# A change to a kernel

A Trainium2 kernel in Tile. Each change is traced through the code before it is run; then its result is given, and at the end why.

## The inputs

From the reference program:

~~~python
D_MODEL = 2048
BATCH = 1
SEQ = 256
DEPTH = 1
GRID_W = 64
D_MIX = D_MODEL
NH_A = 4
DH_A = D_MIX // 2 // NH_A
W_A = NH_A * DH_A
NH_B = 8
DH_B = (D_MIX - W_A) // NH_B
W_B = NH_B * DH_B
CHUNK = 64
WIN_ROWS_MAX = 8
WIN_COLS = 16
D_FF = ((8 * D_MODEL // 3 + 255) // 256) * 256
CONV_W = 3
N_MOD = 6
N_GATES = 4 * NH_A
IN_SIZES = (W_A, W_A, W_A, W_A, N_GATES, W_B, W_B, W_B)
IN_COLS = sum(IN_SIZES)
IN_SPLITS = tuple(int(s) for s in np.cumsum(IN_SIZES)[:-1])
EPS = 1e-6
DEPTH_2 = 2
N_MIXERS = 2
N_A = (DEPTH_2 + N_MIXERS - 1) // N_MIXERS
N_B = DEPTH_2 // N_MIXERS
NORM_EPS = 1e-6
SGU_BLOCK = 128
SGU_WIDTH = 2 * D_MODEL
SGU_GROUPS = 16
SGU_GROUP_DIM = SGU_WIDTH // SGU_GROUPS
MLA_HEADS = 16
Q_LORA_RANK = 448
KV_LORA_RANK = 512
QK_NOPE_DIM = 128
QK_ROPE_DIM = 64
V_HEAD_DIM = 128
MLA_WIDTH = MLA_HEADS * V_HEAD_DIM
ROPE_THETA = 10000.0
Q_BLOCK = 128
_drawn_inputs = setup_inputs
def setup_inputs(seed=0):
    out = dict(first_inputs(seed))
    for name, value in second_inputs(seed + 1).items():
        if name != "x":
            out[name + "_2"] = value
    return out
def setup_inputs(seed=0):
    import zlib
    import numpy as np
    out = dict(_drawn_inputs(seed))
    spreads = {}
    factors = {'g_norm1': 8.0,
     'g_head_a': 8.0,
     'rpb': 8.0,
     'g_norm2': 8.0,
     'conv_b': 8.0,
     'ada_b_2': 3.246,
     'post_g_2': 2.752,
     'sgu_norm_g_2': 6.012,
     'sgu_b_s_2': 5.077,
     'mla_q_norm_g_2': 8.0,
     'mla_kv_norm_g_2': 3.817}
    for name, (base, spread) in spreads.items():
        noise = np.random.default_rng([zlib.crc32(name.encode()), seed]).standard_normal(out[name].shape)
        drawn = base * np.exp(spread * noise) if base else spread * noise
        out[name] = __import__('jax').numpy.asarray(drawn.astype(out[name].dtype))
    for name, factor in factors.items():
        out[name] = (out[name] * factor).astype(out[name].dtype)
    return out
~~~

## The kernel

This version passes the check below. Parts that the changes do not touch are left out, as marked.

~~~python
import itertools
from contextlib import ExitStack
import numpy as np
import concourse.bass as bass
import concourse.tile as tile
from concourse import mybir
from concourse._compat import with_exitstack
F32 = mybir.dt.float32
F32R = mybir.dt.float32r
AF = mybir.ActivationFunctionType
ALU = mybir.AluOpType
AX = mybir.AxisListType
PSUM = bass.MemoryType.PSUM
P = 128
S = 256
NB = 2
D = 2048
KD = D // P
DFF = 5632
KF = DFF // P
NCOL = 1024
KSUB = 2
UNITS = ((0, 1), (1, 1)) + tuple((k, 2) for k in range(2, 16, 2))
CHUNKS = ((0, 1), (1, 1), (2, 2), (4, 2), (6, 4), (10, 6))
LOOK = 2
DIRECT = 10
PIN = True
FILL = 0.0
DELAY = 1
AHEAD = 3
QUICK = 0
HELD = 3
SPLITTERS = ("EngineType.DVE", "EngineType.Activation")
MORE = 1
ZB = 4
ZFROM = 2
ZSTEPS = 2
EXACT = lambda i, gi: i // 2 % 4 == 0
EPS = 1e-6
EXP_SET = "natural_log_exp_and_others"
C_ID, C_UP, C_LO, C_WIN, C_COS, C_SIN, C_REV, C_ALL = 0, 128, 256, 384, 448, 512, 576, 704
class Pinned:
    def __init__(self, tc, engine, state):
        self.tc, self.engine, self.state = tc, engine, state
    def __getattr__(self, name):
        f = getattr(self.engine, name)
        def call(*args, **kw):
            traced = self.tc.nc.cur_bb.bb.instructions
            n = len(traced)
            r = f(*args, **kw)
            if self.state["on"]:
                last = self.state["last"]
                for i in traced[n:]:
# ... lines 54 to 56 left out
                    if key in last:
                        self.tc.add_manual_dep(i, last[key], ORDER, reason="order")
# ... lines 59 to 62 left out
ORDER = mybir.DependencyInfo(mybir.DependencyClass.NoSync, mybir.DependencyReason.DATA)
def constants():
# ... lines 65 to 73 left out
    c[:, C_WIN:C_WIN + 64] = np.tile(np.where(inside, 0.0, 1e30), (2, 1))
# ... lines 75 to 81 left out
def net(ctx: ExitStack, tc: tile.TileContext, I, out: bass.AP, until=None):
    nc = tc.nc
    pin = {"on": False, "after": False, "engines": None, "last": {}}
    V, A, T, SY, G = (Pinned(tc, e, pin) for e in (nc.vector, nc.scalar, nc.tensor, nc.sync, nc.gpsimd))
    def pinned(on, after=False, engines=None):
        pin.update(on=on, after=after, engines=engines)
    def pool(name, bufs=1, stack=ctx, **kw):
        return stack.enter_context(tc.tile_pool(name=name, bufs=bufs, **kw))
# ... lines 90 to 93 left out
    def mm_bank():
        return ps.tile([P, 512], F32, tag="mm", name="mm", bufs=4)
    def at_bank():
        return ps.tile([P, 512], F32, tag="at", name="at", bufs=2)
    def ms_bank():
        return ps.tile([P, 512], F32, tag="ms", name="ms", bufs=2)
    def small(n, tag, bufs=4):
        return sm.tile([P, n], F32, tag=tag, name=tag, bufs=bufs)
    st_pool = [None]
    def stage8():
        return st_pool[0].tile([P, NB, NCOL], F32, tag="b8", name="b8", bufs=1)
    def stage4():
        return st_pool[0].tile([P, NB, 512], F32, tag="b4", name="b4", bufs=2)
    def quarter(j, shape, name, dt=F32):
        return keep.tile(shape, dt, tag=f"q{j}", name=name, bufs=1)
    def w512(tag="w512", bufs=4):
        return sm.tile([P, 512], F32, tag=tag, name=tag, bufs=bufs)
    s1 = ctx.enter_context(ExitStack())
    s1m = pool("s1m", stack=s1)
    f8 = st_pool[0] = pool("f8", stack=s1)
    def slot(tag, shape, name, dt=F32):
        return f8.tile(shape, dt, tag=tag, name=name, bufs=1)
    A.preload_act_table_set(EXP_SET)
    cst = keep.tile([P, C_ALL], F32, name="cst")
    vecT = keep.tile([P, 352 + 32], F32, name="vecT")
    x = keep.tile([P, NB, D], F32, name="x")
    ones = keep.tile([P, P], F32, name="ones")
    mhalf = keep.tile([P, 8], F32, name="mhalf")
    adaT = keep.tile([P, 12, KD], F32, name="adaT")
    biasT = keep.tile([P, 12, KD], F32, name="biasT")
    cond = keep.tile([P, 2 * KD], F32, name="cond")
    mods = keep.tile([P, 5, KD], F32, name="mods")
    ident = cst[:, C_ID:C_ID + P]
    flip = cst[:, C_REV:C_REV + P]
    ones_r = keep.tile([P, P], F32R, name="ones_r")
    V.memset(ones, 1.0)
    V.tensor_copy(ones_r, ones)
    V.memset(mhalf, -0.5)
    rows = slot("f0", [P, 16, P], "rows")
    brows = rows[0:96, 4:6]
    G.memset(rows[:, 0:4], 0.0)
    SY.dma_start(out=rows[0:16, 3, :], in_=I["c"].rearrange("o (k p) -> (o k) p", p=P))
    SY.dma_start(out=rows[16:32, 3, :], in_=I["c_2"].rearrange("o (k p) -> (o k) p", p=P))
    SY.dma_start(out=cst, in_=I["cst"])
    def fm(name, row0, blk, n, width=P, src=None):
        src = I[name] if src is None else src
        SY.dma_start(out=rows[row0:row0 + n, blk, 0:width], in_=src)
    flat = lambda n, p=P: I[n].rearrange("o (k p) -> (o k) p", p=p)
    def load_first():
        SY.dma_start(out=brows[:, 0, :], in_=flat("b_ada"))
        fm("g_norm1", 0, 0, 16, src=flat("g_norm1"))
        fm("g_norm2", 16, 0, 16, src=flat("g_norm2"))
        fm("pre_g_2", 32, 0, 32, src=flat("pre_g_2"))
        fm("g_head_a", 64, 0, 8, src=flat("g_head_a"))
    def load_second():
        SY.dma_start(out=brows[:, 1, :], in_=flat("ada_b_2"))
        cw = I["conv_w"][0].rearrange("j (k p) -> (j k) p", p=P)
        fm("cw", 0, 1, 128, src=cw[0:128])
        fm("cw", 0, 2, 4, src=cw[128:132])
        fm("cb", 4, 2, 44, src=flat("conv_b"))
    def load_third():
        fm("pg", 48, 2, 32, src=flat("post_g_2"))
        fm("ng", 80, 2, 16, src=I["sgu_b_s_2"][0])
        fm("kv", 96, 2, 4, src=flat("mla_kv_norm_g_2"))
        fm("qn", 100, 2, 4, width=112, src=flat("mla_q_norm_g_2", 112))
    def transpose_first():
        pt = ms_bank()
        T.transpose(pt[:, 0:96], brows[:, 0, :], ident[0:96, 0:96])
        T.transpose(pt[:, 96:168], rows[0:72, 0, :], ident[0:72, 0:72])
        V.tensor_copy(biasT[:, 0:6, :].rearrange("p s k -> p (s k)"), pt[:, 0:96])
        V.tensor_copy(vecT[:, 0:72], pt[:, 96:168])
    def transpose_rest():
        pt = ms_bank()
        T.transpose(pt[:, 0:96], brows[:, 1, :], ident[0:96, 0:96])
        T.transpose(pt[:, 96:224], rows[:, 1, :], ident)
        T.transpose(pt[:, 224:328], rows[0:104, 2, :], ident[0:104, 0:104])
        V.tensor_copy(biasT[:, 6:12, :].rearrange("p s k -> p (s k)"), pt[:, 0:96])
        V.tensor_copy(vecT[:, 112:344], pt[:, 96:328])
    def vec(r0, n, blk=0):
        base = (0, 112, 240)[blk] + r0
        return vecT[:, base:base + n]
    pc = ms_bank()
    T.transpose(pc[:, 0:32], rows[0:32, 3, :], ident[0:32, 0:32])
    cT = small(32, "s32")
    V.tensor_copy(cT, pc[:, 0:32])
    e32 = small(32, "s32")
    A.activation(e32, cT, AF.Exp, scale=-1.0)
    V.tensor_scalar(out=e32, in0=e32, scalar1=1.0, scalar2=None, op0=ALU.add)
    V.reciprocal(e32, e32)
    V.tensor_mul(cond, cT, e32)
    def raw_tile():
        return wp.tile([P, KSUB * NCOL], F32, tag="raw", name="raw", bufs=4)
    ada_sets = [("w_ada", 0, j, 0) for j in range(6)] + [("ada_w_2", l, j, 16) for l in range(2) for j in range(3)]
    def ada_products(sets, c0, width, new_raw):
        wn, l, j, k0 = ada_sets[sets[0]]
        ns = len(sets)
        acc = wp.tile([P, NCOL], F32, tag="acc", name="acc", bufs=2)[:, 0:ns * width]
        kpp = KSUB * NCOL // (ns * width)
        src = I[wn][l, :, j * D:(j + ns) * D].rearrange("(k p) (s n) -> p k s n", p=P, s=ns)[:, :, :, c0:c0 + width]
        for kp in range(KD // kpp):
            raw = new_raw()
            for s in range(ns):
                SY.dma_start(out=raw.rearrange("p (k s n) -> p k s n", k=kpp, s=ns)[:, :, s],
                             in_=src[:, kp * kpp:(kp + 1) * kpp, s])
            for k in range(kpp):
                kb = kp * kpp + k
                cs = cond[:, k0 + kb:k0 + kb + 1]
                rk = raw[:, k * ns * width:(k + 1) * ns * width]
                if kb == 0:
                    V.tensor_scalar(out=acc, in0=rk, scalar1=cs, scalar2=None, op0=ALU.mult)
                else:
                    V.scalar_tensor_tensor(out=acc, in0=rk, scalar=cs, in1=acc, op0=ALU.mult, op1=ALU.add)
                if kb < KD - 1:
                    yield "load" if k == kpp - 1 else "product"
        return acc
    def ada_fold(acc):
        pf = ms_bank()
        nb = acc.shape[1] // P
        for b in range(nb):
            T.matmul(pf[:, b:b + 1], lhsT=acc[:, b * P:(b + 1) * P], rhs=ones[:, 0:1], start=True, stop=True)
        return pf[:, 0:nb]
    def ada_store(pf, sets, c0):
        ns, s0 = len(sets), sets[0]
        nb = pf.shape[1] // ns
        cs = slice(c0 // P, c0 // P + nb)
        V.tensor_tensor(out=adaT[:, s0:s0 + ns, cs], in0=pf.rearrange("p (s n) -> p s n", s=ns),
                        in1=biasT[:, s0:s0 + ns, cs], op=ALU.add)
    def ada_unit(si, c0):
        steps = ada_products([si], c0, NCOL, raw_tile)
        while True:
            try:
                if next(steps) == "load":
                    yield
            except StopIteration as done:
                ada_store(ada_fold(done.value), [si], c0)
                yield
                return
    def ada_gen():
        for si in range(2, len(ada_sets)):
            for half in range(2):
                yield from ada_unit(si, half * NCOL)
    ada = ada_gen()
    ada_state = {"done": 0, "credit": 0.0}
    def ada_step():
        try:
            next(ada)
            ada_state["done"] += 1
        except StopIteration:
            pass
    def ada_until(nsets):
        while ada_state["done"] < (nsets - 2) * 16:
            ada_step()
    def stage(total, rate, first=5.0, last=7.0):
        ada_state.update(rate=rate, at=0.0, first=first, last=total - last, credit=0.0)
    def tick(amount):
        ada_state["at"] += amount
        if ada_state["first"] <= ada_state["at"] <= ada_state["last"]:
            ada_state["credit"] += amount * ada_state["rate"]
            while ada_state["credit"] >= 1.0:
                ada_state["credit"] -= 1.0
                ada_step()
    def per_load(nn):
        return 4 if nn <= 512 else 2
    def load_piece(W, ks, i, m, n0, nn):
        r0, pr = ks[i]
        raw = raw_tile()[0:pr, 0:m * nn]
        SY.dma_start(out=raw.rearrange("p (k n) -> p k n", k=m),
                     in_=W[r0:r0 + m * pr, n0:n0 + nn].rearrange("(k p) n -> p k n", p=pr))
        return raw
    more = {"pool": None, "bufs": 0}
    turns = itertools.count()
    def split(src):
        pr, n = src.shape
        turn = next(turns) % (3 + more["bufs"])
        pl, tg, bufs = (wp, "", 3) if turn < 3 else (more["pool"], "x", more["bufs"])
        hi = pl.tile([P, NCOL], F32R, tag="hi" + tg, name="hi", bufs=bufs)[0:pr, 0:n]
        lo = pl.tile([P, NCOL], F32R, tag="lo" + tg, name="lo", bufs=bufs)[0:pr, 0:n]
        A.copy(hi, src)
        V.tensor_tensor(out=lo, in0=src, in1=hi.bitcast(F32), op=ALU.subtract)
        return hi, lo
    def products(hi, lo, kb0, acts, nn, nb, banks, first, last, toks=range(NB)):
        pr = hi.shape[0]
        for b in toks:
            bs = slice(b * P, (b + 1) * P)
            for k, (xh, xl) in enumerate(acts):
                for w, a, st, sp in ((hi, xh, kb0 + k == first, False), (lo, xh, False, False),
                                     (hi, xl, False, kb0 + k == last)):
                    for c in range(nn // nb):
                        T.matmul(banks[b][c][:, 0:nb], lhsT=a[0:pr, bs], rhs=w[:, k * nn + c * nb:k * nn + (c + 1) * nb],
                                 start=st, stop=sp)
    def products_direct(w, kb0, acts, nn, nb, banks, first, last):
        pr = w.shape[0]
        for b in range(NB):
            for k, a in enumerate(acts):
                for c in range(nn // nb):
                    T.matmul(banks[b][c][:, 0:nb], lhsT=a[0:pr, b * P:(b + 1) * P],
                             rhs=w[:, k * nn + c * nb:k * nn + (c + 1) * nb], start=kb0 + k == first, stop=kb0 + k == last)
    def new_banks(nn, nb):
        return [[mm_bank() for _ in range(nn // nb)] for _ in range(NB)]
    def side_banks():
        return [[at_bank()] for _ in range(NB)]
    def stream_steps(W, ks, groups, lhs, evac, exact=None, opens=False, closes=None):
        last = len(ks) - 1
        for gi, (n0, nn, nb) in enumerate(groups):
# ... lines 298 to 335 left out
            yield
    def stream(*args, **kw):
        for _ in stream_steps(*args, **kw):
            pass
    def kblocks(rows_, p=P):
        return [(i * p, p) for i in range(rows_ // p)]
    def cgroups(c0, n, width=512, nb=512):
        return [(c0 + i * width, width, nb) for i in range(n // width)]
    def split_lhs(spool, srcT, order=None, pair=None):
        have = {}
        def get(i, gi):
            if i % 2 == 0:
                kb = order[i] if order else i
                if pair is None:
                    h = spool.tile([P, 2, S], F32R, tag="sh", name="sh", bufs=3)
                    l = spool.tile([P, 2, S], F32R, tag="sl", name="sl", bufs=3)
# ... lines 352 to 360 left out
    def row_bc(cols, dst):
        n = cols.shape[1]
        ch = sm.tile([P, 2, n], F32R, tag="ch", name="ch", bufs=2)
        V.tensor_copy(ch[:, 0], cols)
        V.tensor_tensor(out=ch[:, 1], in0=cols, in1=ch[:, 0].bitcast(F32), op=ALU.subtract)
        for c in range(0, n, 4):
            pt = ms_bank()
            for part in range(2):
                dg = sm.tile([P, 512], F32R, tag="w512", name="dg", bufs=4)
# ... lines 370 to 374 left out
    def row_load(src, n0, n, dst):
        SY.dma_start(out=dst, in_=bass.AP(tensor=src.tensor, offset=n0, ap=[[0, P], [1, n]]))
    def rsqrt_mean(dst, sums, n, width):
        V.tensor_scalar(out=dst, in0=sums, scalar1=1.0 / n, scalar2=EPS, op0=ALU.mult, op1=ALU.add)
        G.tensor_tensor(out=dst, in0=dst, in1=mhalf[:, 0:width], op=ALU.pow)
    def ssq_acc(src, acc):
        j = w512("junk", 1)
        A.activation(j[:, 0:src.shape[-1]], src, AF.Square, accum_out=acc)
    def fold(parts):
        s = small(1, "s1", 8)
        V.tensor_reduce(out=s, in_=parts, axis=AX.X, op=ALU.add)
        return s
    def rsqrt_of(parts, t):
        r = small(1, "rt", 8)
        rsqrt_mean(r, fold(parts[:, t * 4:t * 4 + 4]), D, 1)
        return r
    H = [[None, None], [None, None]]
    def new_half(f):
        for part in range(2):
            H[part][f] = quarter(2 * part + f, [P, 8, S], "h", F32R)
    def h_part(part, kb, n=1):
        return H[part][kb // 8][:, kb % 8:kb % 8 + n, :]
    def h_scaled(k0, rs):
        xs = sm.tile([P, NB, 512], F32, tag="xs", name="xs", bufs=2)
        for t, r in rs.items():
            V.tensor_scalar(out=xs[:, t, :], in0=x[:, t, k0 * P:(k0 + 4) * P], scalar1=r, scalar2=None, op0=ALU.mult)
        return xs
    def h_store(kb, n, ts, pt, a, b):
        w = len(ts) * P
        ht = w512()
        for k in range(n):
            A.activation(ht[:, k * w:(k + 1) * w], pt[:, k * w:(k + 1) * w], AF.Identity,
                         scale=a[:, kb + k:kb + k + 1], bias=b[:, kb + k:kb + k + 1])
        h3 = ht.rearrange("p (k s) -> p k s", k=n)
        c = slice(ts[0] * P, (ts[-1] + 1) * P)
        hh, hl = h_part(0, kb, n)[:, :, c], h_part(1, kb, n)[:, :, c]
        V.tensor_copy(hh, h3)
        V.tensor_tensor(out=hl, in0=h3, in1=hh.bitcast(F32), op=ALU.subtract)
    def h_first(t, r, a, b):
        if t == 0:
            new_half(0)
        for k0 in range(0, KD // 2, 4):
            xs = h_scaled(k0, {t: r})
            pt = ms_bank()
            for k in range(4):
                T.transpose(pt[:, k * P:(k + 1) * P], xs[:, t, k * P:(k + 1) * P], ident)
            pinned(t == 0 and k0 == 0, engines=SPLITTERS)
            h_store(k0, 4, (t,), pt, a, b)
            pinned(False)
    def h_second(rs, a, b):
        new_half(1)
        for k0 in range(KD // 2, KD, 4):
            xs = h_scaled(k0, dict(enumerate(rs)))
            for k in range(0, 4, 2):
                h_store(k0 + k, 2, range(NB), transpose_pair(xs, k * P), a, b)
    def scale_plus_one(dst, sc, g):
        V.scalar_tensor_tensor(out=dst, in0=sc, scalar=1.0, in1=g, op0=ALU.add, op1=ALU.mult)
    def evac_tm(banks, dst, nb=512, scale=None):
        for t in range(NB):
            for c, bk in enumerate(banks[t]):
                d = dst[:, t, c * nb:(c + 1) * nb]
                if scale is not None:
                    A.mul(d, bk[:, 0:nb], scale)
                elif c % 2:
                    V.tensor_copy(d, bk[:, 0:nb])
                else:
                    A.copy(d, bk[:, 0:nb])
    def transpose_pair(src, col, width=P, perm=None):
        pt = ms_bank()
        for k in range(2):
            for t in range(NB):
                T.transpose(pt[0:width, k * S + t * P:][:, :P], src[:, t, col + k * width:][:, :width], perm or ident)
        return pt
    def finish(t):
        with ExitStack():
            for b in range(NB):
                SY.dma_start(out=out[0, b * P:(b + 1) * P, :], in_=t[:, b, :])
    raws = [0]
    def head_raw():
        raws[0] += 1
        return slot(f"h{raws[0] % 3}", [P, KSUB * NCOL], "hraw")
    hf = slot("h3", [P, 8, S], "hf")
    for f in range(2):
        new_half(f)
    r1 = small(2, "r1", 1)
    def load_x():
        for t in range(NB):
            SY.dma_start(out=x[:, t, :], in_=I["x"][0, t * P:(t + 1) * P, :])
        load_first()
    def square_x():
        parts = small(8, "ssq")
        for t in range(NB):
            for c in range(4):
                ssq_acc(x[:, t, c * 512:(c + 1) * 512], parts[:, t * 4 + c:t * 4 + c + 1])
        s2_ = small(2, "s2")
        V.tensor_reduce(out=s2_, in_=parts.rearrange("p (t c) -> p t c", t=NB), axis=AX.X, op=ALU.add)
        rsqrt_mean(r1, s2_, D, 2)
    def unit_cost(ui):
        return 16 * (0.1 + UNITS[ui][1] * 0.27)
    accs = {}
    def unit_products(ui):
        k0, kn = UNITS[ui]
        accs[ui] = yield from ada_products([0, 1], k0 * P, kn * P, head_raw)
    def unit_scaled(ui):
        k0, kn = UNITS[ui]
        xs = sm.tile([P, NB, 256], F32, tag="xs", name="xs", bufs=2)
        for t in range(NB):
            V.tensor_scalar(out=xs[:, t, 0:kn * P], in0=x[:, t, k0 * P:(k0 + kn) * P], scalar1=r1[:, t:t + 1],
                            scalar2=None, op0=ALU.mult)
        return xs
    def unit_folds(ui, xs):
        k0, kn = UNITS[ui]
        pf = ada_fold(accs.pop(ui))
        pt = ms_bank()
        for k in range(kn):
            for t in range(NB):
                T.transpose(pt[:, k * S + t * P:][:, :P], xs[:, t, k * P:(k + 1) * P], ident)
        return pf, pt
    def unit_modulates(ui, pf, pt):
        k0, kn = UNITS[ui]
        qs = slice(k0, k0 + kn)
        ada_store(pf, [0, 1], k0 * P)
        scale_plus_one(mods[:, 0, qs], adaT[:, 1, qs], vec(0, 16)[:, qs])
        h3 = hf[:, k0 % 8:k0 % 8 + kn, :] if k0 < DIRECT else w512().rearrange("p (k s) -> p k s", k=2)[:, 0:kn]
        for k in range(kn):
            A.activation(h3[:, k, :], pt[:, k * S:(k + 1) * S], AF.Identity,
                         scale=mods[:, 0, k0 + k:k0 + k + 1], bias=adaT[:, 0, k0 + k:k0 + k + 1])
        A.copy(h_part(0, k0, kn), h3)
        return h3
    def unit_ends(ui, h3):
        k0, kn = UNITS[ui]
        V.tensor_tensor(out=h_part(1, k0, kn), in0=h3, in1=h_part(0, k0, kn).bitcast(F32), op=ALU.subtract)
    W = I["w_in"][0]
    env = {}
    SLOTS = {"vb": "f0", "va": "f0", "qaT": "f1", "kaT": "h0", "catA": "h0", "catB": "h1", "kbT": "h2", "hA": "h2",
             "qbT": "h3"}
    def fm_tile(name):
        if name not in env:
            env[name] = slot(SLOTS[name], [P, 8, S], name)
        return env[name]
    def tm_tile(name):
        return slot(SLOTS[name], [P, NB, NCOL], name)
    def lhs_h(i, gi):
        return h_part(0, i)[:, 0], h_part(1, i)[:, 0]
    def to_fm(st, name, first, n, scale=None, perm=None):
        dstT = fm_tile(name)
        for k in range(0, n, 2):
            pt = transpose_pair(st, k * P, perm=perm)
            dst = dstT[:, first + k:first + k + 2, :].rearrange("p k s -> p (k s)")
            if scale is not None:
                A.mul(dst, pt, scale)
            else:
                (A.copy if k % 4 else V.tensor_copy)(dst, pt)
    def evac_fm(name, first=0):
        def go(gi, n0, banks):
            st = stage4()
            evac_tm(banks, st)
            to_fm(st, name, first + 4 * gi, 4)
        return go
    QS_B = -P ** -0.5
    pinned(PIN)
    first = unit_products(0)
    while next(first) != "load":
        pass
    next(first)
    load_x()
    for _ in first:
        pass
    square_x()
    transpose_first()
    second = unit_products(1)
    for _ in range(AHEAD):
        next(second)
    xs0 = unit_scaled(0)
    scaled = {1: unit_scaled(1)}
    unit_ends(0, unit_modulates(0, *unit_folds(0, xs0)))
    kb_s = [stage4(), stage4()]
    qk_s = slot("f1", [P, 2, NB, 512], "qk")
    qb_s, ka_s = qk_s[:, 0], qk_s[:, 1]
    vb_s = []
    def vb_tile():
        if not vb_s:
            vb_s.append(tm_tile("vb"))
        return vb_s[0]
    def kb_done():
        for c in range(2):
            to_fm(kb_s[c], "kbT", 4 * c, 4)
    sets = {"A": [(5136, NCOL, lambda c: kb_s[c], kb_done),
                  (4624, 512, lambda c: qb_s, lambda: to_fm(qb_s, "qbT", 4, 4, QS_B, flip))],
            "B": [(6160, NCOL, lambda c: vb_tile()[:, :, c * 512:(c + 1) * 512], lambda: None),
                  (1024, 512, lambda c: ka_s, lambda: to_fm(ka_s, "kaT", 0, 4))]}
    slots = []
    for ci, (k0, kn) in enumerate(CHUNKS):
        for turn, s_ in enumerate("BA" if ci % 2 else "AB"):
            opens = turn == 1 or ci == 0
            closes = turn == 0 or ci == len(CHUNKS) - 1
            for g, (n0, nn, dst, done) in enumerate(sets[s_]):
                per, u = per_load(nn), per_load(nn) // KSUB
                for i in range(k0, k0 + kn, per):
                    m = min(per, k0 + kn - i)
                    for kk in range(0, m, u):
                        ku = min(u, m - kk)
                        slots.append(dict(g=(s_, g), n0=n0, nn=nn, dst=dst, done=done, i=i, m=m, kk=kk, ku=ku,
                                          first=k0 if opens else -1, last=k0 + kn - 1 if closes else -1,
                                          opens=opens and i + kk == k0, closes=closes and i + kk + ku == k0 + kn,
                                          final=ci == len(CHUNKS) - 1, cost=ku * nn / NCOL))
    raw_of, hl_of, banks_of, parked = {}, {}, {}, set()
    def convert(j):
        if j < len(slots):
            s = slots[j]
            if s["kk"] == 0:
                raw_of[s["g"]] = load_piece(W, kblocks(D), s["i"], s["m"], s["n0"], s["nn"])
            src = raw_of[s["g"]][:, s["kk"] * s["nn"]:(s["kk"] + s["ku"]) * s["nn"]]
            hl_of[j] = src if s["i"] < DIRECT else split(src)
    def park(s):
        for t in range(NB):
            for c, bk in enumerate(banks_of[s["g"]][t]):
                d = s["dst"](c)[:, t, :]
                if s["g"] in parked:
                    V.tensor_tensor(out=d, in0=d, in1=bk, op=ALU.add)
                else:
                    A.copy(d, bk)
        parked.add(s["g"])
        if s["final"]:
            s["done"]()
    due = [min(j for j, s in enumerate(slots) if s["i"] + s["kk"] + s["ku"] > k0) - 3 for k0, _ in UNITS]
    started, current, tails, spent = 2, (1, second), [], AHEAD * unit_cost(1) / 16
    for j in range(LOOK):
        convert(j)
    load_second()
    load_third()
    for j, s in enumerate(slots):
        def finish_tails():
            for tail in tails:
                ui, stage_, v = tail
                if stage_ == 1:
                    tail[1:] = [2, unit_modulates(ui, *v)]
                elif stage_ == 2:
                    unit_ends(ui, v)
                    tail[1:] = [3, None]
                    if ui == 1:
                        transpose_rest()
        pace = 0.0
        for u in range(1, len(UNITS)):
            todo = sum(unit_cost(q) for q in range(1, u + 1)) - spent
            room = sum(q["cost"] for q in slots[j:max(due[u], j) + 1])
            pace = max(pace, todo / room)
        direct = s["i"] < DIRECT
        busy_ = (0.0 if direct else 1.2 * s["cost"]) + (2.5 * s["cost"] if j and slots[j - 1]["closes"] else 0) + 0.6 * len(tails)
        budget = max(pace * s["cost"], FILL * (s["cost"] * (5.8 if direct else 4.4) - busy_)) - 0.05
        ended = []
        todo_ = [lambda: convert(j + LOOK), finish_tails]
        while budget > 0 and (started < len(UNITS) or current):
            if current is None:
                current = (started, unit_products(started))
                scaled[started] = unit_scaled(started)
                started += 1
            ui, steps = current
            if next(steps, "end") == "end":
                ended.append(ui)
                current = None
            if todo_:
                todo_.pop(0)()
            budget -= unit_cost(ui) / 16
            spent += unit_cost(ui) / 16
        for f in todo_:
            f()
        tails = [t for t in tails if t[1] < 3]
        if s["opens"]:
            banks_of[s["g"]] = side_banks() if s["g"][1] else new_banks(s["nn"], 512)
        kb = s["i"] + s["kk"]
# ... lines 646 to 649 left out
        else:
            products(*w, kb, [lhs_h(kb + k, 0) for k in range(s["ku"])], *ends)
        for ui in ended:
            if ui < len(UNITS) - QUICK:
                tails.append([ui, -DELAY, None])
            else:
                unit_ends(ui, unit_modulates(ui, *unit_folds(ui, scaled.pop(ui))))
        for tail in tails:
            if tail[1] == 0:
                tail[1:] = [1, unit_folds(tail[0], scaled.pop(tail[0]))]
            elif tail[1] < 0:
                tail[1] += 1
        if s["closes"]:
            if s["final"] and s["g"][0] == "B":
                pinned(True, engines=("EngineType.SP",))
            park(s)
    pinned(False)
    vb = vb_tile()
    stage(48, 1.07, 1.0, 2.0)
    rpb = I["rpb"]
    kbT, qbT, catB = env["kbT"], env["qbT"], fm_tile("catB")
    def neighbours(h):
        pinned(h >= 4, True)
        bt = s1m.tile([P, 6, 64], F32, tag="w256", name="bt", bufs=3)
        for half in range(2):
            SY.dma_start(out=bt[half * 64:half * 64 + 64],
                         in_=bass.AP(tensor=rpb.tensor, offset=(h * 15 + 5 - half) * 31 - 48,
                                     ap=[[1, 64], [31, 6], [1, 64]]))
        V.tensor_tensor(out=bt, in0=cst[:, C_WIN:C_WIN + 64].unsqueeze(1).to_broadcast([P, 6, 64]), in1=bt,
                        op=ALU.subtract)
        pinned(False)
        sc = at_bank()
        for b in range(NB):
            T.matmul(sc[:, b * S:(b + 1) * S], lhsT=qbT[:, h, b * P:(b + 1) * P], rhs=kbT[:, h, :], start=True, stop=True)
        sb = w512()
        mx = small(2, "mx")
        sr = small(2, "sr")
        for b in range(NB):
            bs = slice(b * S, (b + 1) * S)
            V.tensor_tensor_reduce(out=sb[:, bs], in0=sc[:, bs],
                                   in1=bt[:, 2 - 2 * b:6 - 2 * b, :].rearrange("p a c -> p (a c)"),
                                   scale=1.0, scalar=3e38, op0=ALU.add, op1=ALU.min, accum_out=mx[:, b:b + 1])
            A.activation(sb[:, bs], sb[:, bs], AF.Exp, scale=-1.0, bias=mx[:, b:b + 1], accum_out=sr[:, b:b + 1])
        V.reciprocal(sr, sr)
        pp = at_bank()
        for b in range(NB):
            bs = slice(b * S, (b + 1) * S)
            V.tensor_scalar(out=sb[:, bs], in0=sb[:, bs], scalar1=sr[:, b:b + 1], scalar2=None, op0=ALU.mult)
            for s in range(NB):
                T.transpose(pp[:, s * S + b * P:][:, :P], sb[:, b * S + s * P:][:, :P], flip)
        pT = w512()
        A.copy(pT, pp)
        po = at_bank()
        for s in range(NB):
            T.matmul(po[:, 0:S], lhsT=vb[:, s, h * P:(h + 1) * P], rhs=pT[:, s * S:(s + 1) * S],
                     start=s == 0, stop=s == 1)
        V.tensor_copy(catB[:, h, :], po[:, 0:S])
    for h in range(4, 8):
        neighbours(h)
    bg = keep.tile([P, 16], F32, name="bg")
    gt = keep.tile([P, NB, 4, 4], F32, name="gt")
    SY.dma_start(out=bg, in_=bass.AP(tensor=I["b_gates"].tensor, offset=0, ap=[[0, P], [1, 16]]))
    def evac_gates(gi, n0, banks):
# ... lines 713 to 722 left out
        if gi == 1:
            to_fm(st, "qbT", 0, 4, QS_B, flip)
    stream(W, kblocks(D), cgroups(4096, 528, 264, 264), lhs_h, evac_gates)
    def gate_prep():
        f = gt[:, :, 1::2, :]
        li = gt[:, :, 0::2, :]
        sh = lambda t: t.rearrange("p (t d h) -> p t d h", t=NB, d=2)
        lf = keep.tile([P, 16], F32, name="lf")
        bc = keep.tile([P, 16], F32, name="bc")
        gs = keep.tile([P, 16], F32, name="gs")
        em = keep.tile([P, 16], F32, name="em")
        a = small(16, "s16")
        V.scalar_tensor_tensor(out=sh(a), in0=f, scalar=-1.0, in1=f, op0=ALU.mult, op1=ALU.max)
        A.activation(a, a, AF.Exp, scale=-1.0)
        A.activation(a, a, AF.Ln, bias=1.0)
        V.scalar_tensor_tensor(out=sh(lf), in0=f, scalar=0.0, in1=sh(a), op0=ALU.min, op1=ALU.subtract)
        up, lo = cst[:, C_UP:C_UP + P], cst[:, C_LO:C_LO + P]
        pb = ms_bank()
        col = lambda t, d: slice((t * 2 + d) * 4, (t * 2 + d) * 4 + 4)
        T.matmul(pb[:, col(0, 0)], lhsT=up, rhs=lf[:, col(0, 0)], start=True, stop=True)
        T.matmul(pb[:, col(1, 0)], lhsT=ones, rhs=lf[:, col(0, 0)], start=True, stop=False)
# ... lines 744 to 753 left out
        ncm = s1m.tile([4, 2, S], F32, name="ncm")
        pt = ms_bank()
        for d in range(2):
            cur = sm.tile([4, 2 * S], F32, tag="w512", name="scan", bufs=4)
# ... lines 758 to 761 left out
            while k < S:
                nxt = sm.tile([4, 2 * S], F32, tag="w512", name="scan", bufs=4)
# ... lines 764 to 766 left out
                cur = nxt
                k *= 2
            for t in range(NB):
                T.transpose(pt[:, col(t, d)], cur[:, off + t * P:off + (t + 1) * P], ident[0:4, 0:4])
            V.tensor_scalar(out=ncm[:, d, :], in0=cur[:, off:off + S], scalar1=-1.0, scalar2=None, op0=ALU.mult)
        V.tensor_tensor(out=em, in0=bc, in1=pt[:, 0:16], op=ALU.add)
        A.activation(em, em, AF.Exp, scale=-1.0)
        return gs, ncm, em
    gs, ncm, em = gate_prep()
    for h in range(4):
        neighbours(h)
    stream(W, kblocks(D), [(1536, 512, 512)], lhs_h, evac_fm("kaT", 4))
    stream(W, kblocks(D), cgroups(0, NCOL), lhs_h, evac_fm("qaT"))
    kaT, qaT = env["kaT"], env["qaT"]
    va = tm_tile("va")
    stream(W, kblocks(D), cgroups(2048, NCOL), lhs_h,
           lambda gi, n0, bk: evac_tm(bk, va[:, :, gi * 512:(gi + 1) * 512]))
    hA = tm_tile("hA")
    hs = keep.tile([P, 4, NB], F32, name="hs")
    rh = keep.tile([P, 4, NB], F32, name="rh")
    for h in range(4):
        nbc = at_bank()
        for d in range(2):
            T.matmul(nbc[:, d * S:(d + 1) * S], lhsT=ident[0:4, h:h + 1].to_broadcast([4, P]), rhs=ncm[:, d, :], start=True, stop=True)
        sT = at_bank()
        for s in range(NB):
            for k in range(2):
                T.matmul(sT[:, s * S:(s + 1) * S], lhsT=kaT[:, 2 * h + k, s * P:(s + 1) * P], rhs=qaT[:, 2 * h + k, :],
                         start=k == 0, stop=k == 1)
        pm = {}
        for d in range(2):
            for s in range(NB):
                full = d == s
                t0, tn = (0, S) if full else (s * P, P)
                e = s1m.tile([P, 384], F32, tag="w256", name="e", bufs=3)
# ... lines 802 to 809 left out
                p_ = s1m.tile([P, S], F32, tag="pm", name="pm", bufs=4)
# ... lines 811 to 815 left out
        num = sm.tile([P, NB, 2, 256], F32, tag="xs", name="num", bufs=2)
        den = small(4, "den").rearrange("p (t d) -> p t d", t=NB)
        pd = ms_bank()
        for t in range(NB):
            for d in range(2):
                src = [s for s in range(NB) if (d, s, t) in pm]
                for i, s in enumerate(src):
                    T.matmul(pd[:, 2 * t + d:2 * t + d + 1], lhsT=pm[d, s, t], rhs=ones[:, 0:1], start=i == 0,
                             stop=i == len(src) - 1)
        V.tensor_copy(den.rearrange("p t d -> p (t d)"), pd[:, 0:4])
        for t in range(NB):
            pn = ms_bank()
            for d in range(2):
                src = [s for s in range(NB) if (d, s, t) in pm]
                for i, s in enumerate(src):
                    T.matmul(pn[:, d * 256:(d + 1) * 256], lhsT=pm[d, s, t], rhs=va[:, s, h * 256:(h + 1) * 256],
                             start=i == 0, stop=i == len(src) - 1)
            A.copy(num[:, t].rearrange("p d e -> p (d e)"), pn)
        q = sm.tile([P, NB, 2], F32, tag="q4", name="q4", bufs=2)
# ... lines 835 to 844 left out
    def evac_oa(gi, n0, banks):
# ... lines 846 to 855 left out
        for k in range(0, 4, 2):
            pt = transpose_pair(st, k * P)
            for j in range(2):
                kb = 4 * gi + k + j
                A.mul(catA[:, kb, :], pt[:, j * S:(j + 1) * S], vec(64 + kb, 1))
    stream(W, kblocks(D), cgroups(3072, NCOL), lhs_h, evac_oa)
    catA = env["catA"]
    if until == "cat":
        for b, cx in enumerate((catA, catB)):
            SY.dma_start(out=out[0, b * P:(b + 1) * P, :], in_=cx.rearrange("p k s -> p (k s)"))
        return
# ... lines 867 to 881 left out
    def flat8(t):
        return t.rearrange("p t n -> p (t n)")
    def reordered(W_, order):
        return [(kb * P, P) for kb in order]
    order = list(range(8, 16)) + list(range(8))
    parts = small(8, "ssq")
    def cat_pair(kb):
        return (catA if kb < 8 else catB)[:, kb % 8:kb % 8 + 2, :]
    def pair_slot(j):
        t = slot(("f0", "f1", "h3")[j % 3], [P, 2, 4, S], "pair", F32R)
        return t[:, 0, 0:2], t[:, 1, 0:2]
    get = split_lhs(None, cat_pair, order, pair_slot)
    gate = quarter(1, [P, D], "gate")
    W = I["w_out"][0]
    def gates_ready(gi, n0, banks, ts=range(NB)):
        if gi == 0:
            ada_until(3)
            row_bc(adaT[:, 2], gate)
        residual(gate, parts)(gi, n0, banks, ts)
    rs = []
    def block_ends(t):
        if t == 0:
            ada_until(5)
            scale_plus_one(mods[:, 1], adaT[:, 4], vec(16, 16))
        rs.append(rsqrt_of(parts, t))
        h_first(t, rs[t], mods[:, 1], adaT[:, 3])
    def exact(i, gi):
        kb = order[i]
        return (catA if kb < 8 else catB)[:, kb % 8, :] if EXACT(i, gi) else None
    stream(W, reordered(W, order), cgroups(0, D), get, gates_ready, exact, closes=block_ends)
# ... lines 912 to 919 left out
    glu = glu_p.tile([P, KF, S], F32, name="glu")
# ... lines 921 to 941 left out
    def evac_u(gi, n0, banks):
        nch = len(banks[0])
        st = stage4()
        evac_tm(banks, st)
        for k in range(0, 4 * nch, 2):
            fb = n0 // P + k
            pt = transpose_pair(st, k * P)
            gl = glu[:, fb:fb + 2, :].rearrange("p k s -> p (k s)")
            V.tensor_tensor(out=gl, in0=gl, in1=pt, op=ALU.mult)
    W = I["w_up"][0]
    ff_groups = lambda c0: cgroups(c0, DFF)
    stream(W, kblocks(D), ff_groups(DFF), lhs_h, evac_g, opens=True)
# ... lines 954 to 967 left out
        def evac_down(gi, n0, banks, ts=range(NB)):
            if gi == 0:
                ada_until(6)
                row_bc(adaT[:, 5], gate)
            residual(gate, parts, parts2, gfin)(gi, n0, banks, ts)
# ... lines 973 to 1000 left out
    SW = 4096
    s1 = ctx.enter_context(ExitStack())
    sg = pool("sg", stack=s1)
    v = sg.tile([P, NB, SW], F32, name="v")
    wsT = sg.tile([P, 16, P], F32, name="wsT")
    stats = sg.tile([P, NB, 8, 6], F32, name="stats")
    s2 = s1.enter_context(ExitStack())
    st_pool[0] = pool("st3", stack=s2)
    def spatial_weights():
        ws = stage8().rearrange("p t n -> p (t n)").rearrange("p (g s) -> p g s", g=16)
        SY.dma_start(out=ws, in_=I["sgu_w_s_2"][0].rearrange("g t s -> t g s"))
        pinned(True, True)
        G.memset(ws[0:64, :, 64:128], 0.0)
        pinned(False)
        for g in range(0, 16, 4):
            pt = ms_bank()
            for j in range(4):
                T.transpose(pt[:, j * P:(j + 1) * P], ws[:, g + j, :], ident)
            A.copy(wsT[:, g:g + 4, :].rearrange("p g t -> p (g t)"), pt)
    def evac_v(gi, n0, banks):
        for t in range(NB):
            n = n0 - SW
            A.activation(v[:, t, n:n + 512], banks[t][0], AF.Gelu)
            V.bn_stats(out=stats[:, t, n // 512, :], in_=v[:, t, n:n + 512])
        if gi == 0:
            spatial_weights()
    W = I["sgu_w_in_2"][0]
    stream(W, kblocks(D), cgroups(SW, SW), lhs_h, evac_v, opens=True)
# ... lines 1029 to 1036 left out
    for hf in range(2):
        ng = flat8(stage8())
        row_load(I["sgu_norm_g_2"], hf * D, D, ng)
        for t in range(NB):
            for c in range(4):
# ... lines 1042 to 1050 left out
                for j in range(2):
                    A.activation(vc[:, j * 256:(j + 1) * 256], pt[:, j * 256:(j + 1) * 256], AF.Identity,
                                 bias=bsT[:, n // 256 + j:n // 256 + j + 1])
    def evac_mul(func, c0):
        def go(gi, n0, banks):
            for t in range(NB):
                for c, bk in enumerate(banks[t]):
                    n = n0 - c0 + c * 512
                    o = w512()
                    A.activation(o, bk, func)
                    V.tensor_tensor(out=v[:, t, n:n + 512], in0=v[:, t, n:n + 512], in1=o, op=ALU.mult)
        return go
# ... lines 1063 to 1075 left out
        def go(gi, n0, banks, ts=range(NB)):
            if gi == 0:
                ada_until(nsets)
                gm = small(16, "gm", 2)
                V.tensor_tensor(out=gm, in0=gsrc, in1=psrc, op=ALU.mult)
                row_bc(gm, gp)
            for t in ts:
                for c, bk in enumerate(banks[t]):
                    n = n0 + c * 512
                    ssq_acc(bk, sums[:, t * 4 + n // 512:t * 4 + n // 512 + 1])
                    V.tensor_tensor(out=yb[t][:, n:n + 512], in0=bk, in1=gp[:, n:n + 512], op=ALU.mult)
        def end(t, sums_x):
            ry = rsqrt_of(sums, t)
            for c in range(4):
                xc = x[:, t, c * 512:(c + 1) * 512]
                V.scalar_tensor_tensor(out=xc, in0=yb[t][:, c * 512:(c + 1) * 512], scalar=ry, in1=xc,
                                       op0=ALU.mult, op1=ALU.add)
                if sums_x is not None:
                    ssq_acc(xc, sums_x[:, t * 4 + c:t * 4 + c + 1])
                else:
                    SY.dma_start(out=out[0, t * P:(t + 1) * P, c * 512:(c + 1) * 512], in_=xc)
# ... lines 1097 to 1105 left out
        def sgu_ends(t):
            end(t, parts)
            if t == 0:
                ada_until(11)
                scale_plus_one(mods[:, 3], adaT[:, 10], vec(48, 16))
            rs.append(rsqrt_of(parts, t))
            h_first(t, rs[t], mods[:, 3], adaT[:, 9])
# ... lines 1113 to 1122 left out
    oT = ml.tile([P, 16, S], F32, name="oT")
    krT = ml.tile([P, 2, S], F32, name="krT")
    mk = ml.tile([P, S], F32, name="mk")
    cos = cst[:, C_COS:C_COS + 64].rearrange("p (b i) -> p b i", b=NB)
    sin = cst[:, C_SIN:C_SIN + 64].rearrange("p (b i) -> p b i", b=NB)
    def rope(dst, src):
        n = src.shape[2]
        cb = cos.unsqueeze(2).to_broadcast([P, NB, n, 32])
        sb = sin.unsqueeze(2).to_broadcast([P, NB, n, 32])
        a, b = src[:, :, :, 0:32], src[:, :, :, 32:64]
        for half, (f0, f1, op) in enumerate(((cb, sb, ALU.subtract), (sb, cb, ALU.add))):
            tmp = ml.tile([P, NB, 2, 32], F32, tag="rope", name="rope", bufs=2)
            tn, d = tmp[:, :, 0:n, :], dst[:, :, :, half * 32:(half + 1) * 32]
            V.tensor_tensor(out=d, in0=a, in1=f0, op=ALU.mult)
            V.tensor_tensor(out=tn, in0=b, in1=f1, op=ALU.mult)
            V.tensor_tensor(out=d, in0=d, in1=tn, op=op)
    cqhl = ml.tile([P, 2, 4, S], F32R, name="cqhl")
    ckhl = ml.tile([P, 2, 4, S], F32R, name="ckhl")
    def evac_lat(gi, n0, banks):
# ... lines 1142 to 1144 left out
        if gi == 0:
            env["lat"] = lat.tile([P, NB, NCOL], F32, name="lat")
# ... lines 1147 to 1158 left out
        kr2 = lat.tile([P, NB, P], F32, name="kr2")
# ... lines 1160 to 1180 left out
    def evac_z(gi, n0, banks):
        st = stage4()
        for t in range(NB):
            A.activation(st[:, t, :], banks[t][0], AF.Silu)
        for k in range(0, 4, 2):
            pt = transpose_pair(st, k * P)
            kb = (n0 - 1024) // P + k
            o2 = oT[:, kb:kb + 2, :].rearrange("p k s -> p (k s)")
            if kb < ZB:
                (A.copy if k % 4 else V.tensor_copy)(o2, pt)
            else:
                V.tensor_tensor(out=o2, in0=o2, in1=pt, op=ALU.mult)
# ... lines 1193 to 1195 left out
        stream(W_in, kblocks(D), cgroups(0, NCOL), lhs_h, evac_lat, opens=True)
    heads = pool("heads", stack=s2)
    stream(W_in, kblocks(D), cgroups(1024, ZB * P), lhs_h, evac_z)
    def lhs_of(hl_):
        return lambda i, gi: (hl_[:, 0, i, :], hl_[:, 1, i, :])
    QS = float(192 ** -0.5)
    A.preload_act_table_set(EXP_SET)
    def projections(hg):
        qT = heads.tile([P, 2, S], F32, tag="qT", name="qT", bufs=2)
        kT = heads.tile([P, 2, S], F32, tag="kT", name="kT", bufs=2)
        vv = heads.tile([P, NB, 2, P], F32, tag="vv", name="vv", bufs=2)
        qrT = heads.tile([P, S], F32, tag="qrT", name="qrT", bufs=2)
        def evac_q(gi, n0, banks):
# ... lines 1209 to 1212 left out
            qr = ml.tile([P, NB, 2, 64], F32, tag="qr", name="qr", bufs=1)
# ... lines 1214 to 1223 left out
        def evac_kv(gi, n0, banks):
            st = sm.tile([P, NB, 2, P], F32, tag="xs", name="kst", bufs=2)
            for t in range(NB):
                b4 = banks[t][0].rearrange("p (h e d) -> p h e d", h=2, e=2)
                A.copy(st[:, t], b4[:, :, 0, :])
                V.tensor_copy(vv[:, t], b4[:, :, 1, :])
            pt = ms_bank()
            for k in range(2):
                for t in range(NB):
                    T.transpose(pt[:, k * S + t * P:][:, :P], st[:, t, k, :], ident)
            A.copy(kT.rearrange("p k s -> p (k s)"), pt)
# ... lines 1235 to 1258 left out
    def turned(e):
        pp = at_bank()
        for i in range(3):
            T.transpose(pp[:, i * P:(i + 1) * P], e[:, i * P:(i + 1) * P], ident)
        pT = w512()
        A.copy(pT[:, 0:3 * P], pp[:, 0:3 * P])
        return pT
    def values(h, vv, pT):
        po = ms_bank()
        T.matmul(po[:, 0:S], lhsT=vv[:, 0, h % 2, :], rhs=pT[:, 0:S], start=True, stop=False)
        T.matmul(po[:, P:S], lhsT=vv[:, 1, h % 2, :], rhs=pT[:, S:3 * P], start=False, stop=True)
        if h < ZB:
            V.tensor_tensor(out=oT[:, h, :], in0=oT[:, h, :], in1=po[:, 0:S], op=ALU.mult)
        else:
            A.copy(oT[:, h, :], po[:, 0:S])
# ... lines 1274 to 1283 left out
        after = next(steps)
# ... lines 1285 to 1306 left out
_INS = ["x", "c", "w_ada", "b_ada", "g_norm1", "w_in", "b_gates", "g_head_a", "rpb", "w_out", "g_norm2", "w_up",
# ... lines 1308 to 1310 left out
def kernel(**inputs):
# ... lines 1312 to 1315 left out
    for name in _INS + ["cst"]:
        a = constants() if name == "cst" else np.ascontiguousarray(inputs[name])
        arrays[f"in_{name}_dram"] = a
        args[name] = nc.dram_tensor(f"in_{name}_dram", a.shape, mybir.dt.from_np(a.dtype), kind="ExternalInput").ap()
    o = nc.dram_tensor("out_0_dram", (1, S, D), F32, kind="ExternalOutput").ap()
# ... lines 1321 to 1325 left out
~~~

## The check

Each version is built for the chip and then run in the instruction-level simulator with its race detector on. The run must end, and the outputs must be finite and agree with the reference within bounds. A version can fail by a data race, a semaphore race, a deadlock, NaN or inf, wrong values, a read of memory that it has not written, or a refusal by the build. The simulator fills memory that was never written with NaN and refuses most reads of bytes that still belong to an earlier tile. Tile gives a tile its slot at its first write; tiles of one tag take their slots in the order in which the code first writes them, while other ready work may be reordered; a deadlock over slots is found when the kernel is built.

## Change 1, to the kernel above

~~~diff
--- before.py
+++ after.py
@@ -30,6 +30,7 @@
 AHEAD = 3
 QUICK = 0
 HELD = 3
+R0 = 1.25
 SPLITTERS = ("EngineType.DVE", "EngineType.Activation")
 MORE = 1
 ZB = 4
@@ -184,11 +185,11 @@
     def raw_tile():
         return wp.tile([P, KSUB * NCOL], F32, tag="raw", name="raw", bufs=4)
     ada_sets = [("w_ada", 0, j, 0) for j in range(6)] + [("ada_w_2", l, j, 16) for l in range(2) for j in range(3)]
-    def ada_products(sets, c0, width, new_raw):
+    def ada_products(sets, c0, width, new_raw, room=KSUB * NCOL):
         wn, l, j, k0 = ada_sets[sets[0]]
         ns = len(sets)
         acc = wp.tile([P, NCOL], F32, tag="acc", name="acc", bufs=2)[:, 0:ns * width]
-        kpp = KSUB * NCOL // (ns * width)
+        kpp = room // (ns * width)
         src = I[wn][l, :, j * D:(j + ns) * D].rearrange("(k p) (s n) -> p k s n", p=P, s=ns)[:, :, :, c0:c0 + width]
         for kp in range(KD // kpp):
             raw = new_raw()
@@ -449,10 +450,8 @@
         with ExitStack():
             for b in range(NB):
                 SY.dma_start(out=out[0, b * P:(b + 1) * P, :], in_=t[:, b, :])
-    raws = [0]
-    def head_raw():
-        raws[0] += 1
-        return slot(f"h{raws[0] % 3}", [P, KSUB * NCOL], "hraw")
+    raw_pairs = [slot(f"h{2 * i}", [P, 2, NCOL], "hraw") for i in range(2)]
+    raws = itertools.cycle([r[:, j, :] for r in raw_pairs for j in range(2)])
     hf = slot("h3", [P, 8, S], "hf")
     for f in range(2):
         new_half(f)
@@ -474,7 +473,7 @@
     accs = {}
     def unit_products(ui):
         k0, kn = UNITS[ui]
-        accs[ui] = yield from ada_products([0, 1], k0 * P, kn * P, head_raw)
+        accs[ui] = yield from ada_products([0, 1], k0 * P, kn * P, lambda: next(raws), NCOL)
     def unit_scaled(ui):
         k0, kn = UNITS[ui]
         xs = sm.tile([P, NB, 256], F32, tag="xs", name="xs", bufs=2)
@@ -551,6 +550,7 @@
     kb_s = [stage4(), stage4()]
     qk_s = slot("f1", [P, 2, NB, 512], "qk")
     qb_s, ka_s = qk_s[:, 0], qk_s[:, 1]
+    qa_s = slot("h1", [P, 2, NB, 512], "qa")
     vb_s = []
     def vb_tile():
         if not vb_s:
@@ -559,15 +559,19 @@
     def kb_done():
         for c in range(2):
             to_fm(kb_s[c], "kbT", 4 * c, 4)
-    sets = {"A": [(5136, NCOL, lambda c: kb_s[c], kb_done),
+    def qa_done():
+        for c in range(2):
+            to_fm(qa_s[:, c], "qaT", 4 * c, 4)
+    sets = {"C": [(0, NCOL, lambda c: qa_s[:, c], qa_done)],
+            "A": [(5136, NCOL, lambda c: kb_s[c], kb_done),
                   (4624, 512, lambda c: qb_s, lambda: to_fm(qb_s, "qbT", 4, 4, QS_B, flip))],
             "B": [(6160, NCOL, lambda c: vb_tile()[:, :, c * 512:(c + 1) * 512], lambda: None),
                   (1024, 512, lambda c: ka_s, lambda: to_fm(ka_s, "kaT", 0, 4))]}
     slots = []
     for ci, (k0, kn) in enumerate(CHUNKS):
-        for turn, s_ in enumerate("BA" if ci % 2 else "AB"):
-            opens = turn == 1 or ci == 0
-            closes = turn == 0 or ci == len(CHUNKS) - 1
+        for turn, s_ in enumerate("BAC" if ci % 2 else "CAB"):
+            opens = turn > 0 or ci == 0
+            closes = turn < 2 or ci == len(CHUNKS) - 1
             for g, (n0, nn, dst, done) in enumerate(sets[s_]):
                 per, u = per_load(nn), per_load(nn) // KSUB
                 for i in range(k0, k0 + kn, per):
@@ -665,7 +669,7 @@
             park(s)
     pinned(False)
     vb = vb_tile()
-    stage(48, 1.07, 1.0, 2.0)
+    stage(40, R0, 1.0, 2.0)
     rpb = I["rpb"]
     kbT, qbT, catB = env["kbT"], env["qbT"], fm_tile("catB")
     def neighbours(h):
@@ -776,7 +780,6 @@
     for h in range(4):
         neighbours(h)
     stream(W, kblocks(D), [(1536, 512, 512)], lhs_h, evac_fm("kaT", 4))
-    stream(W, kblocks(D), cgroups(0, NCOL), lhs_h, evac_fm("qaT"))
     kaT, qaT = env["kaT"], env["qaT"]
     va = tm_tile("va")
     stream(W, kblocks(D), cgroups(2048, NCOL), lhs_h,
~~~

### Trace

1. The diff, hunk by hunk.
   - `R0 = 1.25`: a new constant.
   - `ada_products`: takes `room`. `kpp` becomes `room // (ns * width)`, with the old value as default.
   - `head_raw`, which cycled tags h0, h1, h2, becomes two tiles `raw_pairs` under h0 and h2. Each is `[P, 2, NCOL]`, and their four halves are cycled.
   - `unit_products`: passes `lambda: next(raws)` and NCOL.
   - `qa_s`: a new tile under tag h1, `[P, 2, NB, 512]`.
   - `qa_done` and set "C": one group, columns 0..1023.
   - Chunk order becomes "CAB"/"BAC", with new `opens` and `closes` tests.
   - `stage(48, 1.07, ...)` becomes `stage(40, R0, ...)`.
   - The later `qaT` stream is removed.

2. Shapes in `ada_products`. Unit 0 has ns=2 and width=128, so kpp=4 with 4 loads. Units of two blocks have width=256, so kpp=2 with 8 loads. The rearrange covers 4·2·128 = 2·2·256 = 1024 elements, the size of `r[:, j, :]`. Yields still number 15 because `if kb < KD - 1` is untouched, so 16 `next` calls per unit still match `unit_cost / 16`. The first `while next(first) != "load"` now stops after kb 3 instead of kb 7, then one more product follows. `ada_unit` keeps the default room, so its kpp stays 2.

3. Are halves overwritten while being read? Load 0 writes h0[0], load 1 h0[1], load 2 h2[0], load 3 h2[1], and load 4 h0[0] again. Load 4 is traced after the four products that read load 0. The overlap is inside one tile, so the access history orders DMA after VectorE. Each such dependency points backward in trace order and agrees with the pinned order. The half size equals the amount each load fills, so no product reads unwritten bytes.

4. Sizes under the f8 tags. `[P,2,NCOL]` is 8192 bytes a partition, as is `[P,2,NB,512]`, equal to the old `hraw` and `[P,8,S]`. No tag grows.

5. Set C's open and close flags.
   - Chunk 0, "CAB": C opens and closes, A opens and closes, B opens only.
   - Chunk 1, "BAC": B has turn 0, so it continues and closes. A opens and closes, C opens.
   - Chunk 2, "CAB": C closes, A does both, B opens.
   - Chunk 5, "BAC": B continues and closes, A does both, C opens and closes through `ci == len(CHUNKS) - 1`.

   Every open has one close, with `first` = k0 in the opening chunk and `last` in the closing one.

6. PSUM banks. C uses `new_banks(1024, 512)`, four mm banks, and no at banks. Can C and A0 or B0 be open together? Only the last set of a chunk stays open, and the next chunk starts with it. When B is left open, it holds four mm and two at banks and B0 closes next. Each following `new_banks` is traced after the park that reads the previous four, so the four slots suffice.

7. The slot list has 5 entries in chunk 0 (j0-4), 5 in chunk 1 (j5-9), 8 in chunk 2 (j10-17), 8 in chunk 3 (j18-25), 16 in chunk 4 (j26-41) and 24 in chunk 5 (j42-65). `due` becomes unit1: 2, unit2: 7, unit3: 15, unit4: 23, unit5: 25, unit6: 39, unit7: 41, unit8: 43.

8. Is each unit ready before its block is multiplied? A unit that ends in slot j enters `tails` at -1 and reaches 0 there. It folds at the end of j+1, modulates in j+2, and `unit_ends` runs in j+3 before that slot's products. At j = due, `pace * cost` equals the whole remaining work. The 0.05 taken off is less than one step (0.37 or 0.64), so the last step still runs. Unit 1 ends by j2 and is ready at j5, the first slot needing kb 1. Unit 5 ends by j25 and is ready at j28, where C reaches kb 8. Unit 8 ends by j43 and is ready at j46.

9. Can units come too fast for the two `xs` and two `acc` slots? Unit u+2 must not start before unit u folds, one slot after its end. The starting pace is the largest of 4.81/2.5=1.92, 15.05/6.5=2.32, 25.29/14=1.81, 45.77/24=1.91 and 76.49/42=1.82, so 2.32. A two-block unit costs 10.24, over four cost-1 slots; later paces are near 1.75, about six slots. Unit 0 folds before the loop. Fold(u) therefore precedes the first write of unit u+2, and no slot cycle arises.

10. `hf` reuse. Unit 5 writes `hf[:, 0:2]` no earlier than about j20, given its cumulative work. The readers of kb 0 and 1 in chunks 0 and 1 end at j9. The printed index is `k0 % 8`; the direct branch's own index is left out.

11. Tag f0. `vb` is first written by B0's park at j5. `transpose_rest`, the last reader of `rows`, is traced when unit 1 finishes, at j5 at the latest inside `todo_`, before the products and park. The new order keeps this because B still closes first in chunk 1.

12. Tag h0. `kaT` is first written at B1's final park, j50; the last unit product is by j43. Tag h2: `kbT` at j56 is later still. Both `raw_pairs` tiles are finished by then.

13. Tag f1, the sharpest question: `qaT` is now written while `qk_s` may still be needed. The last readers of `qk_s` are `to_fm(ka_s, ...)` at j50 and `to_fm(qb_s, ...)` at j59. `qa_done` runs at j65, because chunk 5 is "BAC". The slot is released by the earlier-traced accesses of `qk_s`, so for the slot the write of `qaT` waits on those only.

14. Tag h1. `qa_s` is first written by `A.copy` at j0, since C is not in `parked`. It gets VectorE adds at j11, j25, j29 and j65. Boundary pairs merge in PSUM, giving chunks {0}, {1,2}, {3}, {4}, {5} for C. Correction: chunks 3 and 4 share one accumulation, C opening at j24 and closing at j29, so parks are j0, j11, j29 and j65. All 16 blocks are counted once. `catB` takes h1 after `qa_done`'s transposes.

15. Values of `qaT`. Columns 0..1023 and no scale or flip match the removed `evac_fm("qaT")`. `to_fm(qa_s[:, c], "qaT", 4 * c, 4)` fills blocks 0-3 and 4-7. `env["qaT"]` exists before it is read. Blocks below DIRECT now multiply in plain fp32, as A and B do, which loses no precision.

16. Operands: PSUM reads are by ScalarE and VectorE, one PSUM input each, outputs in SBUF. Pinning after B's final close is SP only and now also covers C. The tail of C is therefore reorderable, but its mm banks and `qaT` follow the tag order.

17. Background `ada` steps. The new stage allows about 37·1.25 = 46 steps against 45·1.07 = 48. `ada_until(3)` needs 16, and later needs are topped up by `ada_until`. `stream_steps` is left out, so its ticks are not traced.

18. Weighing. No fault was met. The riskiest new access is the write of `qaT` into f1 at j65, closed by the "BAC" order of the last chunk. Next is `raw_pairs` holding h0 and h2 for the whole head, closed by unit 8's due of 43 against j50. What remains is the unseen code around f1 and the ada pacing. The forecast is that the version passes.

Verdict before the run: it passes the check (chance of passing: 84 in 100).

### Result

The version passed the check.

## Why change 1 passed

A near version deadlocked:

~~~text
DeadlockException: Deadlock detected!
Tile hraw_102 (needed by I-118, InstDMACopy from kernel.py::51) is waiting for a slot of tag 'h0' of pool 'f8' (bufs=1); all of that tag's slots are held by hraw_101.
If the tiles on a line above must be live at the same time, raise bufs= for their tag or give some of them another tag.
  line 1323, in kernel: with tile.TileContext(nc, schedule_with_timeline_sim=True) as tc:
~~~

From that version to this one:

~~~diff
--- before.py
+++ after.py
@@ -451,5 +451,6 @@
             for b in range(NB):
                 SY.dma_start(out=out[0, b * P:(b + 1) * P, :], in_=t[:, b, :])
-    raws = itertools.cycle([slot(f"h{2 * i}", [P, 2, NCOL], "hraw")[:, j, :] for i in range(2) for j in range(2)])
+    raw_pairs = [slot(f"h{2 * i}", [P, 2, NCOL], "hraw") for i in range(2)]
+    raws = itertools.cycle([r[:, j, :] for r in raw_pairs for j in range(2)])
     hf = slot("h3", [P, 8, S], "hf")
     for f in range(2):
~~~

The easiest place to break was the change from a fresh `hraw` tile per load to four views reused for the whole head. `slot` gives every tag `bufs=1`, so only one live tile fits under h0 and one under h2. The printed version calls `slot` once per `i`, in `raw_pairs = [slot(f"h{2 * i}", [P, 2, NCOL], "hraw") for i in range(2)]`, and then takes both halves `r[:, j, :]` from that one tile.

The near version put `slot(...)` inside the comprehension over `i` and `j`, so it made four tiles, two per tag. Load 0 would use the first h0 tile and load 1 the second, while load 4, at the start of unit 1, returns to the first through `itertools.cycle`. The first tile's release depends on all its accesses, the later ones included, and in pinned order these come after load 1. The message fits: `hraw_102`, needed by the DMA I-118, waits for tag `'h0'`, held by `hraw_101`. That I-118 is load 1 is likely; the message does not say so.

With one tile per tag, load 4 only waits for the products that read load 0. The rule comes from `bufs=1` in the code and from the message. The near version ended in the build, so no program reached a chip.

The trace in hindsight. The forecast was right. Step 3 decided it: "The overlap is inside one tile", so reuse is an ordinary backward dependency. It did not ask how often `slot` is called per tag, which is what the near version got wrong. Step 18 closed `raw_pairs` by the later users of h0 and h2, a real condition but not the one that failed next door.

The recounted slots (66), dues, paces and step totals hold. Step 14 first lists an add at "j25"; the true parks are j0, j11, j29 and j65, as its own correction says.

Step 10 rested partly on the left-out direct index and step 17 on the left-out `stream_steps`. The pass settles both doubts for the checker, as it does the write of `qaT` into f1.

To carry over. When per-load tiles become long-lived views that are cycled, count how many times the allocation call runs per tag against `bufs`, and check that no later tile of the tag is first written while `bufs` earlier ones are still to be used again.
